# A change to a kernel

A Trainium2 kernel in Tile. Each change is traced through the code before it is run; then its result is given, and at the end why.

## The inputs

From the reference program:

~~~python
D_MODEL = 2048
BATCH = 1
SEQ = 256
DEPTH = 1
DEC_BATCH = 8
DEC_SEQ = 8
PAST_LEN = 1024
PAGE_SIZE = 128
D_CONV = D_MODEL // 2
CONV_WIDTH = 3
HEAD_DIM = 64
N_HEADS = (D_MODEL // 2) // HEAD_DIM
N_KV_HEADS = N_HEADS // 4
GROUP = N_HEADS // N_KV_HEADS
D_ATTN = N_HEADS * HEAD_DIM
D_KV = N_KV_HEADS * HEAD_DIM
WINDOW = 128
NUM_BUCKETS = 32
MAX_DISTANCE = 128
D_FF = -(-8 * D_MODEL // (3 * 256)) * 256
EPS = 1e-6
SPLIT_SIZES = (D_CONV, D_CONV, D_CONV, D_ATTN, D_KV, D_KV, D_MODEL, D_MODEL)
D_IN_PROJ = 3 * D_CONV + D_ATTN + 2 * D_KV + 2 * D_MODEL
kernel_name = 'hybrid_shortconv_swa_sink_decoder_step'
_drawn_inputs = setup_inputs
def setup_inputs(seed: int = 0) -> dict:
    key = jax.random.key(seed)
    ks = jax.random.split(key, 20)
    f32 = jnp.float32
    wc = min(WINDOW, PAST_LEN)
    def nrm(k, shape, scale):
        return jax.random.normal(k, shape, f32) * scale
    return {
        'x_prompt': nrm(ks[0], (BATCH, SEQ, D_MODEL), 1.0),
        'x_sample': nrm(ks[1], (DEC_BATCH, DEC_SEQ, D_MODEL), 1.0),
        'cache_k': nrm(ks[2], (DEPTH, DEC_BATCH, wc, N_KV_HEADS, HEAD_DIM), 1.0),
        'cache_v': nrm(ks[3], (DEPTH, DEC_BATCH, wc, N_KV_HEADS, HEAD_DIM), 1.0),
        'state_conv': nrm(ks[4], (DEPTH, DEC_BATCH, CONV_WIDTH - 1, D_CONV), 1.0),
        'rel_bias': nrm(ks[5], (NUM_BUCKETS, N_HEADS), 0.5),
        'w_in': nrm(ks[6], (DEPTH, D_MODEL, D_IN_PROJ), D_MODEL ** -0.5),
        'w_conv': nrm(ks[7], (DEPTH, CONV_WIDTH, D_CONV), CONV_WIDTH ** -0.5),
        'w_conv_out': nrm(ks[8], (DEPTH, D_CONV, D_MODEL), D_CONV ** -0.5),
        'sinks': nrm(ks[9], (DEPTH, N_HEADS), 0.5),
        'w_attn_out': nrm(ks[10], (DEPTH, D_ATTN, D_MODEL), D_ATTN ** -0.5),
        'w_o': nrm(ks[11], (DEPTH, D_MODEL, D_MODEL), D_MODEL ** -0.5),
        'g_mix': 1.0 + nrm(ks[12], (DEPTH, D_MODEL), 0.02),
        'g_ffn': 1.0 + nrm(ks[13], (DEPTH, D_MODEL), 0.02),
        'w_gate': nrm(ks[14], (DEPTH, D_MODEL, D_FF), D_MODEL ** -0.5),
        'w_up': nrm(ks[15], (DEPTH, D_MODEL, D_FF), D_MODEL ** -0.5),
        'w_down': nrm(ks[16], (DEPTH, D_FF, D_MODEL), D_FF ** -0.5),
        'g_final': 1.0 + nrm(ks[17], (D_MODEL,), 0.02),
    }
def setup_inputs(seed=0):
    import zlib
    import numpy as np
    out = dict(_drawn_inputs(seed))
    spreads = {}
    factors = {'sinks': 8.0, 'g_ffn': 4.149, 'g_final': 2.825}
    for name, (base, spread) in spreads.items():
        noise = np.random.default_rng([zlib.crc32(name.encode()), seed]).standard_normal(out[name].shape)
        drawn = base * np.exp(spread * noise) if base else spread * noise
        out[name] = __import__('jax').numpy.asarray(drawn.astype(out[name].dtype))
    for name, factor in factors.items():
        out[name] = (out[name] * factor).astype(out[name].dtype)
    return out
~~~

## The kernel

This version passes the check below. Parts that the changes do not touch are left out, as marked.

~~~python
import math
from contextlib import ExitStack
import concourse.bass as bass
import concourse.tile as tile
from concourse import mybir
from concourse._compat import with_exitstack
F32 = mybir.dt.float32
F32R = mybir.dt.float32r
AF = mybir.ActivationFunctionType
ALU = mybir.AluOpType
AX = mybir.AxisListType
PSUM = bass.MemoryType.PSUM
D = 2048
TP, NB, TS = 256, 8, 8
T = TP + NB * TS
DC = 1024
NH, NKV, HD, GRP = 16, 4, 64, 4
DKV = NKV * HD
WIN = 128
NBK = 32
FF = 5632
EPS = 1e-6
NEG = -1.0e30
P = 128
KC = D // P
CW = 256
KT = 4
O_B, O_C, O_H, O_Q = 0, DC, 2 * DC, 3 * DC
O_K = O_Q + NH * HD
O_V = O_K + DKV
O_GC = O_V + DKV
O_GA = O_GC + D
EL = 384
TOK = [(0, 128), (128, 128), (256, 64)]
PIECES = (16, 16, 12)
KP = 2
SW = 512
SUMS = ("T1", "T3", "T2", "T4")
@with_exitstack
def hybrid_layer(ctx: ExitStack, tc: tile.TileContext, a: dict, o: list):
# ... lines 41 to 43 left out
    cst = ctx.enter_context(tc.tile_pool(name="cst", bufs=1))
    early = ExitStack()
    wp = ctx.enter_context(tc.tile_pool(name="wp", bufs=3, side="right"))
    wk = [early.enter_context(tc.tile_pool(name="wk", bufs=2, side="right"))]
    more = []
    turn = {"wraw": 0, "whi": 0, "wlo": 0}
    ring = {"wraw": 4, "whi": 3, "wlo": 3}
    acc = ctx.enter_context(tc.tile_pool(name="acc", bufs=4, space=PSUM))
    aux = ctx.enter_context(tc.tile_pool(name="aux", bufs=4, space=PSUM))
    dr = ctx.enter_context(tc.tile_pool(name="dr", bufs=1, space=bass.MemoryType.DRAM))
    def ps_acc(name):
        return acc.tile([P, 512], F32, tag="acc", name=name)
    def ps_aux(name):
        return aux.tile([P, 512], F32, tag="aux", name=name)
    uid = [0]
    def u(s):
        uid[0] += 1
        return f"{s}_{uid[0]}"
    def after(*marks):
        es = ExitStack()
        for m in marks:
            es.enter_context(tc.issue_after(m.ins))
        return es
    UL = TP + 2 + NB * (TS + 2)
    def tmp(tag, name):
        return wk[0].tile([P, UL], F32, tag=tag, name=u(name))
    def ring_tile(tag, shape, dt):
        extra = {"wraw": 2, "whi": 1, "wlo": 1}[tag]
        i = turn[tag]
        turn[tag] = (i + 1) % (ring[tag] + (extra if more else 0))
        if i >= ring[tag]:
            return more[0].tile(shape, dt, tag=tag, name=u(tag), bufs=extra)
        return wp.tile(shape, dt, tag=tag, name=u(tag), bufs=ring[tag])
    def load_block(src, shape, behind=()):
        raw = ring_tile("wraw", shape, F32)
        n = src.shape[-1] // shape[-1]
        nc.sync.dma_start(raw[:, :n, :], src.rearrange("p (k n) -> p k n", k=n))
        hi, lo = ring_tile("whi", shape, F32R), ring_tile("wlo", shape, F32R)
        last["low"] = lo
        with after(*behind):
            split_to(hi[:, :n, :], lo[:, :n, :], raw[:, :n, :])
        return hi, lo
    def split_to(hi, lo, src):
        last["hi"] = nc.scalar.activation(hi, src, AF.Copy)
        last["lo"] = nc.vector.tensor_sub(lo, src, hi.bitcast(F32))
# ... lines 89 to 91 left out
    def tick():
        if side_work[0] is not None:
            with after(*(last[k] for k in ("hi", "lo", "mm") if k in last)):
                next(side_work[0], None)
    def product(wt, xh, xl, name):
        ps = [ps_acc(u(name)) for _ in range(2)]
        k0, nk, n = 0, wt.shape[0] * KT, KT
        for b in range(wt.shape[0]):
# ... lines 100 to 103 left out
            for k, c in order:
                kc = k0 + k
                for i, (w, x) in enumerate(((hi, xh), (hi, xl), (lo, xh))):
                    last["mm"] = nc.tensor.matmul(
                        ps[c][:, :T], w[:, k, c * P:(c + 1) * P], x(kc),
                        start=(kc == 0 and i == 0), stop=(kc == nk - 1 and i == 2),
                    )
            k0 += n
            while pending:
                with after(last["lo"]):
                    pending.pop(0)()
            tick()
        return ps
    def flip(ap):
        *rest, (step, n) = ap.ap
        return bass.AP(ap.tensor, ap.offset + (n - 1) * step, [*rest, (-step, n)])
    NP_ = FF // P // (2 * KP)
    w_s = {
        (n, g, i): dr.tile([P, KP * SW], F32, name=f"{n}_{g}_{i}")
        for n in SUMS for g in range(2) for i in range(NP_)
    }
    marks = cst.tile([1, 200], F32, name="marks")
    pace = cst.tile([1, 1], F32, name="pace")
    paced = [0]
    def at_pace():
        i = paced[0]
        paced[0] += 1
        nc.vector.tensor_copy(marks[:, i:i + 1], last["low"][0:1, 0, 0:1].bitcast(F32))
        return nc.gpsimd.tensor_copy(pace, marks[:, i:i + 1])
    def flat(ap):
        return ap.rearrange("p n -> (p n)").rearrange("(a b) -> a b", b=2048)
    def block(n, g, i):
        return w_s[n, g, i] if n in SUMS else w_d[n][g, i]
    def sum_steps():
        units = []
        k0 = 0
        for nf in PIECES:
            n = nf // (2 * KP)
            units += [(g, i) for g in range(2) for i in range(k0, k0 + n)]
            k0 += n
        stages = []
        for dst, first, second in (
            ("T1", "B11", "B12"), ("T3", "B22", "B12"), ("T2", "T1", "B22"), ("T4", "T2", "B21"),
        ):
            stages += [(dst, first, False), (dst, second, True)]
        for s in range(len(units) + len(stages) - 1):
            for x in reversed(range(len(stages))):
                if 0 <= s - x < len(units):
                    g, i = units[s - x]
                    yield stages[x], g, i
    sums = sum_steps()
    def sum_step():
        step = next(sums, None)
        if step is None:
            return
        (dst, src, add), g, i = step
        p = at_pace()
        with after(p):
            if add:
                nc.gpsimd.dma_start(flat(block(dst, g, i)), flat(block(src, g, i)), accum_op=ALU.add, max_dma_last_dim=8192)
            else:
                nc.gpsimd.dma_start(flat(block(dst, g, i)), flat(block(src, g, i)))
    ident = cst.tile([P, P], F32, name="ident")
    nc.gpsimd.memset(ident, 0.0)
# ... lines 168 to 171 left out
    busy = cst.tile([P, P], mybir.dt.bfloat16, name="busy")
    nc.vector.memset(busy, 1.0)
    ones = cst.tile([P, P], F32, name="ones")
    nc.vector.memset(ones, 1.0)
    st_sb = cst.tile([P, 8, 2 * NB], F32, name="st_sb")
    sink_bc = cst.tile([P, NH], F32, name="sink_bc")
    nsink = cst.tile([P, NH], F32, name="nsink")
    sink_s = cst.tile([P, 1], F32, name="sink_s")
    bias_s = cst.tile([P, WIN + TS], F32, name="bias_s")
    blk = cst.tile([64, NB], F32, name="blk")
    rb = cst.tile([P, T], F32, name="rb")
    rbsq = cst.tile([P, T], F32, name="rbsq")
    rbq = cst.tile([P, T], F32, name="rbq")
    def root_steps(v, s, r, out):
        nc.scalar.activation(r, v, AF.Abs_reciprocal_sqrt)
        nc.vector.scalar_tensor_tensor(s, r, -0.5, r, op0=ALU.mult, op1=ALU.mult)
        nc.vector.tensor_mul(s, s, v)
        nc.vector.scalar_tensor_tensor(out, s, 1.5, r, op0=ALU.add, op1=ALU.mult)
    xp = ctx.enter_context(tc.tile_pool(name="xp", bufs=1))
    xh_t = xp.tile([P, KC, T], F32R, tag="xh", name="xh_t")
    xl_t = xp.tile([P, KC, T], F32R, tag="xl", name="xl_t")
    first = xp.tile([P, 56 + KC * T], F32, tag="hT", name="first")
# ... lines 194 to 198 left out
    e_scr = dr.tile([NH, EL], F32, name="e_scr")
    def xh(kc):
        return xh_t[:, kc, :]
    def xl(kc):
        return xl_t[:, kc, :]
    def in_pair(i, name):
        return product(a["w_in"][i], xh, xl, name)
    zp = ExitStack()
    zz = zp.enter_context(tc.tile_pool(name="zz", bufs=1, side="right"))
    qs = zz.tile([P, 2, NB, GRP * TS], F32, name="qs")
    kT = zz.tile([P, 2, T], F32, name="kT")
    vT = zz.tile([P, 2, T], F32, name="vT")
    vn = [zz.tile([P, DKV], F32, name=f"vn{t}") for t in range(3)]
    pr_p = ExitStack()
    pr = pr_p.enter_context(tc.tile_pool(name="pr", bufs=1, side="right"))
    sp = ExitStack()
    st = sp.enter_context(tc.tile_pool(name="st", bufs=1))
    def x_load(c0, n, eng):
        eng.dma_start(hT[:, c0:c0 + n, :], a["x"][:, 56 + c0 * T:56 + (c0 + n) * T].rearrange("p (k t) -> p k t", k=n))
    nc.scalar.dma_start(first[:, 0:56 + T], a["x"][:, 0:56 + T])
    x_load(1, 1, nc.scalar)
    nc.scalar.activation(ones[0:1, 0:1], ones[0:1, 0:1], AF.Copy)
    wm = ps_aux("wm")
    for _ in range(9):
        nc.tensor.matmul(
            wm.rearrange("p (r n) -> p r n", r=4), busy, busy.unsqueeze(1).to_broadcast([P, 4, P]), start=True, stop=True
        )
    mark = {}
    def x_prep(kc):
        m1 = nc.scalar.activation(xh_t[:, kc, :], hT[:, kc, :], AF.Copy, scale=g_mix[:, kc:kc + 1])
        m2 = nc.vector.scalar_tensor_tensor(
            xl_t[:, kc, :], hT[:, kc, :], g_mix[:, kc:kc + 1], xh_t[:, kc, :].bitcast(F32),
            op0=ALU.mult, op1=ALU.subtract,
        )
        mark[kc] = (m1, m2)
    def square_step(k):
        sq = rbsq if k == 0 else tmp("tc", "sq")[:, :T]
        nc.scalar.activation(sq, hT[:, k, :], AF.Square)
        if k:
            nc.vector.tensor_add(rbsq, rbsq, sq)
    def norm_root(v, out):
        pb = ps_aux(u("pb"))
        nc.tensor.matmul(pb[:, :T], ones, rbsq, start=True, stop=True)
        nc.vector.tensor_scalar(v, pb[:, :T], 1.0 / D, EPS, op0=ALU.mult, op1=ALU.add)
        root_steps(v, rbsq, out, out)
    CK = 2 * DKV
    XA = {0: ((2, 1),), 1: ((3, 1),), 2: ((4, 2),), 3: ((6, 2),), 4: ((8, 2),), 5: ((10, 2),), 6: ((12, 4),)}
    def kv_product(tiles):
        ps = [ps_acc(u("kv")) for _ in range(4)]
        k0 = 0
        for i, n in enumerate(tiles):
# ... lines 250 to 252 left out
            raw = st.tile([P, 1, CK], F32, name=u("raw1")) if n == 1 else ring_tile("wraw", [P, 2, CK], F32)
            for h in range(1 if i else 2):
                hs_ = slice(h * DKV, h * DKV + DKV) if i == 0 else slice(0, CK)
                nc.sync.dma_start(raw[:, :n, hs_], a["w_kv"][:, k0:k0 + n, hs_])
            for c0, cn in XA.get(i, ()):
                x_load(c0, cn, nc.sync)
            hi, lo = ring_tile("whi", [P, 2, CK], F32R), ring_tile("wlo", [P, 2, CK], F32R)
            last["low"] = lo
            if i:
                with after(*mark[k0 + n - 1]):
                    split_to(hi[:, :n, :], lo[:, :n, :], raw[:, :n, :])
            else:
                halves = [slice(h * DKV, h * DKV + DKV) for h in range(2)]
                for h_ in halves:
                    cast = nc.vector.tensor_copy(hi[:, :n, h_], raw[:, :n, h_])
# ... lines 268 to 278 left out
            for k, c, m in steps:
                kc = k0 + k
                w, x = ((hi, xh), (hi, xl), (lo, xh))[m]
                last["mm"] = nc.tensor.matmul(
                    ps[c][:, :T], w[:, k, c * P:(c + 1) * P], x(kc),
                    start=(kc == 0 and m == 0), stop=(kc == KC - 1 and m == 2),
                )
            k0 += n
            tick()
        return ps
    rel = st.tile([NBK, NH], F32, name="rel")
    oh = st.tile([NBK, WIN], F32, name="oh")
    sk = a["sinks"]
    def start_rest():
        for _ in range(3):
# ... lines 294 to 301 left out
        with after(at_pace()):
            nc.gpsimd.dma_start(sink_bc, a["sinks_u"].partition_broadcast(P))
            nc.gpsimd.dma_start(sink_s, bass.AP(sk.tensor, sk.offset, [[1, NH], [0, TS], [1, 1]]))
            nc.gpsimd.dma_start(st_sb, a["state_conv"])
            nc.gpsimd.dma_start(blk, a["c_block"])
        square_step(next(todo))
        yield
        pe_ = ps_aux("pe_")
        nc.tensor.matmul(pe_[:NH, :WIN], rel, oh, start=True, stop=True)
        e_sb = st.tile([NH, EL], F32, name="e_sb")
        nc.vector.memset(e_sb, NEG)
# ... lines 313 to 322 left out
        nc.gpsimd.dma_start(
            bias_s, bass.AP(e_scr.tensor, e_scr.offset + WIN - TS, [[EL, NH], [1, TS], [1, WIN + TS]])
        )
        yield
# ... lines 327 to 329 left out
    def kv_out(c):
        dst = (kT if c < 2 else vT)[:, c % 2, :]
        if c % 2:
            nc.scalar.activation(dst, ps_kv[c][:, :T], AF.Copy)
        else:
            nc.vector.tensor_copy(dst, ps_kv[c][:, :T])
    for c in range(4):
# ... lines 337 to 339 left out
    yy = yp.enter_context(tc.tile_pool(name="yy", bufs=1))
    cv_h = yy.tile([P, 8, T], F32R, name="cv_h")
    cv_l = yy.tile([P, 8, T], F32R, name="cv_l")
    at_h = yy.tile([P, 8, T], F32R, name="at_h")
    at_l = yy.tile([P, 8, T], F32R, name="at_l")
    g18 = yy.tile([P, 8, 2 + 2 * NB], F32, name="g18")
    q_sb = pr.tile([P, 8, TP], F32, name="q_sb")
    def kv_natural(t):
        t0, tn = TOK[t]
        pk = ps_aux(u("pk"))
        for j in range(2):
            nc.tensor.transpose(pk[:tn, j * P:(j + 1) * P], vT[:, j, t0:t0 + tn], ident)
        nc.scalar.activation(vn[t][:tn, :], pk[:tn, 0:DKV], AF.Copy)
        if t == 1:
            nc.gpsimd.dma_start(nv_p[0, 0].rearrange("t h d -> t (h d)"), vn[1])
        elif t == 2:
            nc.gpsimd.dma_start(nv_s[0, :, WIN - TS:WIN].rearrange("b t h d -> b t (h d)"), vn[2][:tn, :])
    def cache_steps():
        for dst, s in ((nk_s, a["cache_k"]), (nv_s, a["cache_v"])):
            for b in range(0, NB, 4):
                yield (
                    dst[0, b:b + 4, 0:WIN - TS].rearrange("b t h d -> b (t h d)"),
                    s[0, b:b + 4, TS:WIN].rearrange("b t h d -> b (t h d)"),
                )
    PARTS = ((0, 0, WIN), (1, WIN, 3 * WIN))
    def bias_load(j, gp):
        bias = pr.tile([P, 4 * 2 * WIN], F32, tag="bias", name=u("bias"), bufs=2)
        bias = bias.rearrange("p (a g k) -> p a g k", a=2, g=2)
        for par in range(2):
            h0 = (2 * j + par) * GRP + gp * 2
            nc.gpsimd.dma_start(
                bias[:, par],
                bass.AP(e_scr.tensor, e_scr.offset + h0 * EL, [[1, P], [EL, 2], [1, 2 * WIN]]),
            )
        return bias
    def prompt_scores(j, gp, bias):
        s = pr.tile([P, 4, 3 * WIN], F32, tag="s", name=u("s"), bufs=1)
        ps0 = [ps_aux(u("ps0")) for _ in range(2)]
        ps1 = [ps_aux(u("ps1")) for _ in range(2)]
        for gi in range(2):
            for par in range(2):
                rows = slice(par * 64, par * 64 + 64)
                nc.tensor.matmul(
                    ps1[par][:, gi * 256:(gi + 1) * 256], q_sb[rows, j * 4 + gp * 2 + gi, WIN:2 * WIN],
                    kT[rows, j, 0:2 * WIN], start=True, stop=True,
                )
        for gi in range(2):
            for par in range(2):
                rows = slice(par * 64, par * 64 + 64)
                nc.tensor.matmul(
                    ps0[par][:, gi * WIN:(gi + 1) * WIN], q_sb[rows, j * 4 + gp * 2 + gi, 0:WIN],
                    kT[rows, j, 0:WIN], start=True, stop=True,
                )
        for par in range(2):
            nc.vector.tensor_add(
                s[:, par * 2:par * 2 + 2, WIN:3 * WIN], ps1[par].rearrange("p (g k) -> p g k", g=2),
                flip(bias[:, par]),
            )
            nc.vector.tensor_add(
                s[:, par * 2:par * 2 + 2, 0:WIN], ps0[par][:, 0:2 * WIN].rearrange("p (g k) -> p g k", g=2),
                flip(bias[:, par, :, 0:WIN]),
            )
        return s
    def prompt_softmax(j, gp, s):
        mx = wk[0].tile([P, 2, 4], F32, tag="mx", name=u("mx"))
        den = wk[0].tile([P, 2, 4], F32, tag="den", name=u("den"))
        es = wk[0].tile([P, 2, 4], F32, tag="es", name=u("es"))
        un = j * 2 + gp
        def heads(t):
            return t[:, un * 4:un * 4 + 4].unsqueeze(1).to_broadcast([P, 2, 4])
        for i, k0, k1 in PARTS:
            nc.vector.tensor_reduce(mx[:, i, :], s[:, :, k0:k1], axis=AX.X, op=ALU.max)
        nc.vector.scalar_tensor_tensor(
            mx, mx, -1.0, heads(nsink), op0=ALU.mult, op1=ALU.min,
        )
        nc.vector.tensor_add(es, heads(sink_bc), mx)
        for i, k0, k1 in PARTS:
            for n in range(4):
                nc.scalar.activation(
                    s[:, n, k0:k1], s[:, n, k0:k1], AF.Exp, bias=mx[:, i, n:n + 1],
                    accum_out=den[:, i, n:n + 1],
                )
        nc.scalar.activation(es, es, AF.Exp)
        return den, es
    def prompt_norm(s, den, es):
        nc.vector.tensor_add(den, den, es)
        nc.vector.reciprocal(den, den)
        for i, k0, k1 in PARTS:
            if i == 0:
                nc.vector.tensor_tensor(
                    s[:, :, k0:k1], s[:, :, k0:k1],
                    den[:, i, :].unsqueeze(2).to_broadcast([P, 4, k1 - k0]), op=ALU.mult,
                )
            else:
                for n in range(4):
                    nc.scalar.activation(s[:, n, k0:k1], s[:, n, k0:k1], AF.Copy, scale=den[:, i, n:n + 1])
    def turn_store(dst, src):
        for rb in range(4):
            nc.gpsimd.dma_start(
                dst[:, rb, :].rearrange("(c i) n -> i c n", i=32), src[rb * 32:rb * 32 + 32]
            )
    def prompt_turn(s):
        tb = pr.tile([P, 4, 3, 4, 32], F32, tag="pt_turn", name=u("pt_turn"), bufs=1)
        nc.vector.transpose(
            tb.rearrange("p c b n i -> p n b c i"), s.rearrange("p n (b c i) -> p n b c i", b=3, c=4)
        )
        d = dr.tile([P, 4, 3 * P], F32, name=u("p_d"))
        turn_store(d, tb.rearrange("p c b n i -> p c (b n i)"))
        return d
    def prompt_back(d):
        pt = pr.tile([P, 4, 3, 4, 32], F32, tag="pT", name=u("pT"), bufs=1)
        nc.gpsimd.dma_start(pt.rearrange("p q b n i -> p q (b n i)"), d)
        return pt
    def prompt_pv(j, gp, pt):
        po = ps_aux(u("po"))
        steps = ((0, 0, 0, True, True), (1, 0, 1, True, False), (1, 1, 2, False, True))
        for b, t, kb, st_, sp_ in steps:
            for par in range(2):
                kv = j * 2 + par
                nc.tensor.matmul(
                    po[par * 64:(par + 1) * 64, b * 256:(b + 1) * 256].rearrange("p (q n) -> p q n", q=4),
                    vn[t][:, kv * HD:(kv + 1) * HD],
                    pt[:, :, kb, par * 2:par * 2 + 2, :].rearrange("p q g i -> p q (g i)"),
                    start=st_, stop=sp_,
                )
        src = po.rearrange("p (q g i) -> p g q i", q=8, g=2)
        ch = j * 4 + gp * 2
        dh = at_h[:, ch:ch + 2, 0:TP].rearrange("p g (q i) -> p g q i", q=8)
        dl = at_l[:, ch:ch + 2, 0:TP].rearrange("p g (q i) -> p g q i", q=8)
        nc.scalar.activation(dh, src, AF.Copy)
        nc.vector.tensor_sub(dl, src, dh.bitcast(F32))
    def prompt_attention():
        units = [(j, gp) for j in range(2) for gp in range(2)]
        bias = {0: bias_load(*units[0])}
        sc, back, pts = {}, {}, {}
        yield
        for i in range(len(units) + 1):
            if i > 0:
                pts[i - 1] = prompt_back(back.pop(i - 1))
            if i < len(units):
                if i + 1 < len(units):
                    bias[i + 1] = bias_load(*units[i + 1])
                sc[i] = prompt_scores(*units[i], bias.pop(i))
            yield
            if i < len(units):
                den, es = prompt_softmax(*units[i], sc[i])
            yield
            if i < len(units):
                prompt_norm(sc[i], den, es)
            yield
            if i < len(units):
                back[i] = prompt_turn(sc.pop(i))
            yield
            if i > 0:
                prompt_pv(*units[i - 1], pts.pop(i - 1))
            yield
    W2 = WIN + TS
    def sample_attention(sm):
        kf = sm.tile([P, NB, 2, W2], F32, name="kf")
        cv = sm.tile([P, NB, DKV], F32, name="cvs")
        s = sm.tile([P, NB, W2], F32, name="s_s")
        for h in range(2):
            bs = slice(h * 4, h * 4 + 4)
            nc.gpsimd.dma_start(kf[:, bs, :, 0:WIN], a["c_keys"][:, bs])
        for h in range(2):
            bs = slice(h * 4, h * 4 + 4)
            nc.gpsimd.dma_start(cv[:, bs, :], a["cache_v"][0, bs].rearrange("b t h d -> t b (h d)"))
        for j in range(2):
            nc.vector.tensor_copy(
                kf[:, :, j, WIN:W2], kT[:, j, TP:T].rearrange("p (b t) -> p b t", b=NB)
            )
        yield
        yield
        for base, n in ((0, 3), (3, 3), (6, 2)):
            ps = ps_aux(u("pss"))
            for c in range(base, base + n):
                o0 = (c - base) * W2
                for kv in range(NKV):
                    j, par = kv // 2, kv % 2
                    rows = slice(par * 64, par * 64 + 64)
                    nc.tensor.matmul(
                        ps[kv * 32:(kv + 1) * 32, o0:o0 + W2], qs[rows, j, c, :], kf[rows, c, j, :],
                        start=True, stop=True,
                    )
            nc.vector.tensor_add(
                s[:, base:base + n, :], ps[:, 0:n * W2].rearrange("p (b k) -> p b k", b=n),
                flip(bias_s).unsqueeze(1).to_broadcast([P, n, W2]),
            )
        yield
        mx = wk[0].tile([P, NB], F32, tag="smx", name="smx")
        den = wk[0].tile([P, NB], F32, tag="sden", name="sden")
        es = wk[0].tile([P, NB], F32, tag="ses", name="ses")
        nc.vector.tensor_reduce(mx, s, axis=AX.X, op=ALU.max)
        nc.vector.tensor_scalar(mx, mx, sink_s, -1.0, op0=ALU.max, op1=ALU.mult)
        nc.vector.tensor_scalar(es, mx, sink_s, None, op0=ALU.add)
        yield
        for b in range(NB):
            nc.scalar.activation(
                s[:, b, :], s[:, b, :], AF.Exp, bias=mx[:, b:b + 1], accum_out=den[:, b:b + 1]
            )
        nc.scalar.activation(es, es, AF.Exp)
        yield
        nc.vector.tensor_add(den, den, es)
        nc.vector.reciprocal(den, den)
        nc.vector.tensor_tensor(s, s, den.unsqueeze(2).to_broadcast([P, NB, W2]), op=ALU.mult)
        pn = sm.tile([P, NB, TS], F32, name="pnew")
        nc.vector.tensor_copy(pn, s[:, :, WIN:W2])
        yield
        tw = sm.tile([P, 4, NB, 32], F32, name="tw")
# ... lines 549 to 551 left out
        tn_ = sm.tile([P, 2, 32], F32, name="tn")
        nc.vector.transpose(tn_, pn.rearrange("p (c b) t -> p c (b t)", c=2))
        d_w = dr.tile([P, 4, NB * 32], F32, name="d_w")
        d_n = dr.tile([64, 4, 32], F32, name="d_n")
# ... lines 556 to 559 left out
        ptw = sm.tile([P, 4, NB, 32], F32, name="ptw")
        nc.gpsimd.dma_start(ptw.rearrange("p r b i -> p r (b i)"), d_w)
        pns = sm.tile([64, P], F32, name="pns")
# ... lines 563 to 565 left out
        ptn = sm.tile([64, NB, P], F32, name="ptn")
        nc.vector.tensor_tensor(
            ptn, pns.unsqueeze(1).to_broadcast([64, NB, P]), blk.unsqueeze(2).to_broadcast([64, NB, P]),
            op=ALU.mult,
        )
        yield
        yield
        pos = [ps_aux(u("spo")) for _ in range(2)]
        for j in range(2):
            for par in range(2):
                kv = j * 2 + par
                nc.tensor.matmul(
                    pos[j][par * 64:(par + 1) * 64, 0:256].rearrange("p (b r) -> p b r", b=NB),
                    vn[2][:64, kv * HD:(kv + 1) * HD], ptn[:, :, kv * 32:(kv + 1) * 32],
                    start=True, stop=False,
                )
        for b in range(NB):
            for j in range(2):
                for par in range(2):
                    kv = j * 2 + par
                    nc.tensor.matmul(
                        pos[j][par * 64:(par + 1) * 64, b * 32:(b + 1) * 32],
                        cv[:, b, kv * HD:(kv + 1) * HD], ptw[:, kv, b, :],
                        start=False, stop=(b == NB - 1),
                    )
            if b % 4 == 3:
                yield
        for j in range(2):
            src = pos[j][:, 0:256].rearrange("p (b g t) -> p g b t", b=NB, g=GRP)
            dh = at_h[:, j * 4:j * 4 + 4, TP:T].rearrange("p g (b t) -> p g b t", b=NB)
            dl = at_l[:, j * 4:j * 4 + 4, TP:T].rearrange("p g (b t) -> p g b t", b=NB)
            nc.scalar.activation(dh, src, AF.Copy)
            nc.vector.tensor_sub(dl, src, dh.bitcast(F32))
        yield
    rooted = []
    def kv_work():
        norm_root(rbq, rb)
        rooted.append(True)
        nc.vector.tensor_scalar(rbq, rb, HD ** -0.5, None, op0=ALU.mult)
        nc.vector.tensor_mul(rbsq, rb, rb)
        yield
        for t in (vT, kT):
            nc.vector.tensor_mul(t, t, rb.unsqueeze(1).to_broadcast([P, 2, T]))
        yield
        for t in range(3):
            kv_natural(t)
        nc.gpsimd.dma_start(k_new, kT)
        yield
    def attention():
        yield from prompt_attention()
        pr_p.close()
        with tc.tile_pool(name="sm", bufs=1, side="right") as sm:
            yield from sample_attention(sm)
    def q_out(j, gp, ps):
        for c in range(2):
            g = gp * 2 + c
            nc.vector.tensor_mul(q_sb[:, j * 4 + g, :], ps[c][:, :TP], rbq[:, :TP])
            nc.vector.tensor_mul(
                qs[:, j, :, g * TS:(g + 1) * TS], ps[c][:, TP:T].rearrange("p (b t) -> p b t", b=NB),
                rbq[:, TP:T].rearrange("p (b t) -> p b t", b=NB),
            )
    held = []
    for j in range(2):
        for gp in range(2):
            ps = in_pair(j * 2 + gp, "q")
            held.append(lambda j=j, gp=gp, ps=ps: q_out(j, gp, ps))
            if rooted:
                pending.extend(held)
                held.clear()
    attended = attention()
    def middle_work():
        n = 0
        while True:
            next(attended, None)
            n += 1
            if n % 2 or n % 16 == 0:
                sum_step()
            yield
    side_work[0] = middle_work()
    for cp in range(4):
# ... lines 646 to 653 left out
        for c in range(2):
            ch = cp * 2 + c
            ue = tmp("tb", "ue")
            us = ue[:, TP + 2:UL].rearrange("p (b t) -> p b t", b=NB)
            nc.gpsimd.memset(ue[:, 0:2], 0.0)
            nc.gpsimd.tensor_copy(us[:, :, 0:2], st_sb[:, ch, :].rearrange("p (b j) -> p b j", b=NB))
            nc.vector.tensor_mul(ue[:, 2:TP + 2], ps[c][:, :TP], c_sb[c][:, :TP])
            nc.vector.tensor_mul(
                us[:, :, 2:], ps[c][:, TP:T].rearrange("p (b t) -> p b t", b=NB),
                c_sb[c][:, TP:T].rearrange("p (b t) -> p b t", b=NB),
            )
            nc.gpsimd.tensor_copy(g18[:, ch, 0:2], ue[:, TP:TP + 2])
            nc.gpsimd.tensor_copy(g18[:, ch, 2:].rearrange("p (b j) -> p b j", b=NB), us[:, :, TS:])
            cv = tmp("tc", "cv")
            n = UL - 2
            nc.scalar.activation(cv[:, :n], ue[:, 0:n], AF.Copy, scale=wcv[:, ch:ch + 1])
            for jj in (1, 2):
                nc.vector.scalar_tensor_tensor(
                    cv[:, :n], ue[:, jj:jj + n], wcv[:, jj * 8 + ch:jj * 8 + ch + 1], cv[:, :n],
                    op0=ALU.mult, op1=ALU.add,
                )
            cs = cv[:, TP + 2:UL].rearrange("p (b t) -> p b t", b=NB)[:, :, 0:TS]
            nc.gpsimd.tensor_tensor(cv[:, :TP], cv[:, :TP], rb[:, :TP], op=ALU.mult)
            nc.gpsimd.tensor_tensor(cs, cs, rb[:, TP:T].rearrange("p (b t) -> p b t", b=NB), op=ALU.mult)
            conv.append((cv, cs))
        ps = in_pair(12 + cp, "B")
        for c in range(2):
            ch = cp * 2 + c
            cv, cs = conv[c]
            t = tmp("td", "bc")
            nc.vector.tensor_mul(t[:, :TP], ps[c][:, :TP], cv[:, :TP])
            nc.vector.tensor_mul(
                t[:, TP:T].rearrange("p (b t) -> p b t", b=NB),
                ps[c][:, TP:T].rearrange("p (b t) -> p b t", b=NB), cs,
            )
            split_to(cv_h[:, ch, :], cv_l[:, ch, :], t[:, :T])
    nc.gpsimd.dma_start(g_new, g18)
    left = sum(1 for _ in attended)
# ... lines 692 to 695 left out
    mm = mp_.enter_context(tc.tile_pool(name="mm", bufs=1, side="right"))
    m_h = mm.tile([P, KC, T], F32R, name="m_h")
    m_l = mm.tile([P, KC, T], F32R, name="m_l")
    def gate_work():
        for dst, src in cache_steps():
            with after(at_pace()):
                nc.gpsimd.dma_start(dst, src)
            yield
            sum_step()
            yield
        while True:
            sum_step()
            yield
# ... lines 709 to 711 left out
    def sum_work(gap):
        while True:
            sum_step()
            for _ in range(gap):
                yield
    side_work[0] = gate_work()
    for mp in range(8):
# ... lines 719 to 727 left out
        for c in range(2):
            nc.vector.tensor_mul(sg["gc", c], ps[c][:, :T], sg["gc", c])
        ps = product(a["w_attn_out"][mp], lambda k: at_h[:, k, :], lambda k: at_l[:, k, :], "ya")
        for c in range(2):
            t = sg["ga", c]
# ... lines 733 to 736 left out
    hp = ctx.enter_context(tc.tile_pool(name="hp", bufs=1))
    rb2 = rbq
    hr = hp.tile([P, 2, D], F32, name="hr")
    hs = hp.tile([P, D], F32, name="hs")
    nc.gpsimd.memset(hs[64:, :], 0.0)
    hh_t = xp.tile([P, KC, T], F32R, tag="xh", name="hh_t")
    hl_t = xp.tile([P, KC, T], F32R, tag="xl", name="hl_t")
    h_d = dr.tile([T, D], F32, name="h_d")
    tp_ = ExitStack()
    turn_pool = tp_.enter_context(tc.tile_pool(name="tp", bufs=1))
    side_work[0] = sum_work(3)
    turned = []
    def h_turn(k):
        if k % 4 == 0:
            turned.append(turn_pool.tile([P, T // 32, 4 * 32], F32, tag="turned", name=u("turned"), bufs=2))
# ... lines 752 to 755 left out
        if k % 4 == 3:
            for q in range(4):
                c0 = q * 512 + (k // 4) * P
                nc.gpsimd.dma_start(
                    h_d[:, c0:c0 + P].rearrange("(b i) n -> i b n", i=32), tb[q * 32:q * 32 + 32]
                )
    for mp in range(8):
        ps = product(a["w_o"][mp], lambda k: m_h[:, k, :], lambda k: m_l[:, k, :], "wo")
        for c in range(2):
            k = mp * 2 + c
            nc.vector.tensor_add(hT[:, k, :], ps[c][:, :T], hT[:, k, :])
            nc.scalar.activation(hh_t[:, k, :], hT[:, k, :], AF.Copy, scale=g_ffn[:, k:k + 1])
            nc.vector.scalar_tensor_tensor(
                hl_t[:, k, :], hT[:, k, :], g_ffn[:, k:k + 1], hh_t[:, k, :].bitcast(F32),
# ... lines 770 to 776 left out
    more.append(ctx.enter_context(tc.tile_pool(name="wx", bufs=1, side="right")))
    wk[0] = ctx.enter_context(tc.tile_pool(name="wk2", bufs=2, side="right"))
    turn.update(wraw=0, whi=0, wlo=0)
    fp = ctx.enter_context(tc.tile_pool(name="fp", bufs=1))
    NK = max(PIECES) // 2
    a_h = fp.tile([P, 7, NK, P], F32R, name="a_h")
    a_l = fp.tile([P, 5, NK, P], F32R, name="a_l")
    sf = fp.tile([P, 8, P], F32, name="sf")
    xf = fp.tile([P, 3, 64], F32, name="xf")
    A_OF = {"P1": 0, "P2": 1, "Q4": 2, "Q5": 3, "P6": 4, "P7": 5, "Q3": 6}
    def staging():
        t = xp.tile([P, KC * T], F32R, tag="hT", name="stage")
        sa = t[:, 0:3 * NK * P].rearrange("p (v k n) -> p v k n", v=3, k=NK)
        al2 = t[:, 3 * NK * P:5 * NK * P].rearrange("p (v k n) -> p v k n", v=2, k=NK)
        return sa, al2
    made = []
    early_q4, held_q4, scales = [], [], []
    def a_parts(kk):
        sa, al2 = made[0]
        nc.vector.tensor_sub(sf[:, 3, :], sf[:, 7, :], sf[:, 2, :])
        nc.vector.tensor_sub(sf[:, 5, :], sf[:, 0, :], sf[:, 7, :])
        nc.vector.tensor_sub(sf[:, 4, :], sf[:, 3, :], sf[:, 0, :])
        nc.vector.tensor_add(sf[:, 6, :], sf[:, 1, :], sf[:, 4, :])
        nc.vector.tensor_sub(xf[:, 2, :], xf[:, 1, :], xf[:, 0, :])
        nc.scalar.activation(a_h[:, :, kk, :], sf[:, 0:7, :], AF.Copy)
        nc.vector.tensor_sub(a_l[:, :, kk, :], sf[:, 0:5, :], a_h[:, 0:5, kk, :].bitcast(F32))
        nc.vector.tensor_sub(al2[:, :, kk, :], sf[:, 5:7, :], a_h[:, 5:7, kk, :].bitcast(F32))
        nc.scalar.activation(sa[:, :, kk, 0:64], xf, AF.Copy)
        nc.vector.tensor_sub(sa[:, :, kk, 64:P], xf, sa[:, :, kk, 0:64].bitcast(F32))
    def a_store(c, ps, g):
        dst = sf[:, 0:8:7, :] if c == 0 else sf[:, 1:3, :]
        nc.vector.tensor_mul(
            dst, ps[:, 0:TP].rearrange("p (t n) -> p t n", t=2), g[:, 0:TP].rearrange("p (t n) -> p t n", t=2)
        )
        nc.vector.tensor_mul(xf[:, c, :], ps[:, TP:T], g[:, TP:T])
    usum = fp.tile([P, SW], F32, name="usum")
    STREAMS = {
# ... lines 814 to 816 left out
    ORDER = (("P1", "P6"), ("P2", "Q5"), ("P7",), ("Q3",), ("Q4",))
    LAST = (("P1", "P6"), ("P2", "P7"), ("Q3",), ("Q5",), ("Q4",))
    SHARED = {"a": ("P1", "P2"), "b": ("P7", "Q3")}
    def merge(prod, b, n1, n2):
        add, sub = nc.vector.tensor_add, nc.vector.tensor_sub
        both = b.unsqueeze(1).to_broadcast([P, 2, SW])
# ... lines 823 to 826 left out
        elif prod == "P1":
            nc.scalar.activation(usum, b, AF.Copy)
            add(hr[:, 0, n1], hr[:, 0, n1], b)
        elif prod == "P6":
# ... lines 831 to 836 left out
        elif prod == "P2":
            add(hr[:, 0, n1], hr[:, 0, n1], b)
        else:
            add(hr[:, 1, n1], hr[:, 1, n1], b)
    def down(g, k0, nk, done):
        sa, al2 = made[0]
        samp, ahead = {}, []
        n1 = slice(g * 2 * SW, (g * 2 + 1) * SW)
        n2 = slice((g * 2 + 1) * SW, (g * 2 + 2) * SW)
        ends = final[0] and g == 1
        for prods in LAST if ends else ORDER:
            bank = {prod: ps_acc(u(prod)) for prod in prods}
            pair = [bank[prods[0]], ps_acc(u("half"))] if ends and prods == ("Q4",) else None
            for prod in prods:
                side = STREAMS[prod][2]
                if side and side not in samp:
                    samp[side] = ps_aux(u("n" + side))
            for i in range(nk // KP):
                if ends and scales and i:
                    with after(last["lo"]):
                        t, ns = scales.pop(0)
                        scaled(hr[:, t, :], ns)
                if ends and prods == ("Q5",) and i == 1:
                    sample_whole(n1, n2)
                elif ends and prods == ("Q5",) and i == 2:
                    sample_root()
                for prod in prods:
                    name, xv, side = STREAMS[prod]
                    v = A_OF[prod]
                    if ahead:
                        hi, lo = ahead.pop(0)
                    else:
                        hi, lo = load_block(block(name, g, k0 // KP + i), [P, KP, SW])
                    if pair:
# ... lines 871 to 873 left out
                        for j, h in order:
                            kk = i * KP + j
                            xh_, xl_ = a_h[:, v, kk, :], a_l[:, v, kk, :]
                            for m, (x, w) in enumerate(((xh_, hi), (xl_, hi), (xh_, lo))):
                                last["mm"] = nc.tensor.matmul(
                                    pair[h][:, 0:256], x, w[:, j, h * 256:h * 256 + 256],
                                    start=(kk == 0 and m == 0), stop=(kk == nk - 1 and m == 2),
# ... lines 881 to 914 left out
            if final[0] and g == 0 and prods in ORDER[1:3]:
                i = len(early_q4)
                if not i:
                    held_q4.append(xp.tile([P, KC * T], F32R, tag="xl", name="held_q4"))
# ... lines 919 to 953 left out
    for piece, nf in enumerate(PIECES):
# ... lines 955 to 971 left out
        if piece == len(PIECES) - 1:
            final[0] = True
            assert next(sums, None) is None
            gt = xp.tile([P, KC * T], F32, tag="xh", name="gt")
# ... lines 976 to 988 left out
        HALF = -0.5 / D
        def gain_loads():
# ... lines 991 to 998 left out
            with after(at_pace()):
                for h in range(2):
# ... lines 1001 to 1003 left out
                    )
        def square(src, dst):
            return nc.scalar.activation(jk[:src.shape[0], :src.shape[-1]], src, AF.Square, accum_out=dst)
        def scaled(y, ns):
            return nc.vector.tensor_mul(y[:, ns], y[:, ns], gfb[:y.shape[0], ns])
        def rows_done(t, ns):
            c = ns.start // SW
            square(hr[:, t, ns], ssf[:, t, c:c + 1])
            scaled(hr[:, t, :], ns)
        def sample_sum(h, n1, n2):
            top, low = slice(h * 64, h * 64 + 64), slice(64 - h * 64, 128 - h * 64)
            ns = (n1, n2)[h]
            nc.gpsimd.dma_start(ysm[top, 0, :], hs[top, ns])
            nc.gpsimd.dma_start(ysm[top, 0, :], hs[low, ns], accum_op=ALU.add)
        def sample_part(g, src):
            square(src, ssf[:, 2, g:g + 1])
            nc.vector.tensor_mul(ysm[:, g, :], src, gs_[:, g, :])
        def sample_whole(n1, n2):
            pz = ps_aux(u("pz"))
            for h, ns in enumerate((n1, n2)):
                nc.tensor.matmul(
                    pz[h * 64:h * 64 + 64, :], sel[:, 0:64], hs[:, ns], start=True, stop=True
                )
            sample_part(1, pz)
# ... lines 1028 to 1043 left out
        def sample_root():
            pz = ps_aux("pzs")
            nc.tensor.matmul(pz[:, 0:2], sel, ssf[:, 2, 0:2], start=True, stop=True)
            r = root(2, pz[:, 0:2])
            ended.append(nc.scalar.activation(ysm[:, 0, :], ysm[:, 0, :], AF.Copy, scale=r))
            ended.append(nc.vector.tensor_scalar(ysm[:, 1, :], ysm[:, 1, :], r, None, op0=ALU.mult))
            ys = y_s.flatten_outer_dims().rearrange("t (g h n) -> t h g n", g=2, h=2)
            for h in range(2):
                nc.gpsimd.dma_start(ys[:, h], ysm[h * 64:h * 64 + 64])
        def before_last(n2):
            c = n2.start // SW
            nc.vector.memset(ssf[:, 1, c - 1:c], 0.0)
            s1 = small[:, 29:30]
            nc.vector.tensor_reduce(s1, ssf[:, 1, :], axis=AX.X, op=ALU.add)
            nc.vector.tensor_scalar(s1, s1, HALF, -0.5 * EPS, op0=ALU.mult, op1=ALU.add)
        def refine(v, s, r):
            first = nc.scalar.activation(r, v, AF.Abs_reciprocal_sqrt, scale=2.0)
            nc.vector.scalar_tensor_tensor(s, r, v, r, op0=ALU.mult, op1=ALU.mult)
            nc.vector.scalar_tensor_tensor(r, s, 1.5, r, op0=ALU.add, op1=ALU.mult)
            return first
        def mean(t, parts):
            s1, v1, s, r = [small[:, 16 + t * 4 + i:17 + t * 4 + i] for i in range(4)]
            nc.vector.tensor_reduce(s1, parts, axis=AX.X, op=ALU.add)
            return nc.vector.tensor_scalar(v1, s1, HALF, -0.5 * EPS, op0=ALU.mult, op1=ALU.add), (v1, s, r)
        def root(t, parts):
            _, vsr = mean(t, parts)
            refine(*vsr)
            return vsr[2]
# ... lines 1072 to 1116 left out
_IN = ['x', 'w_kv', 'w_in', 'w_conv_out', 'w_attn_out', 'w_o', 'w_gate', 'w_up', 'w_down', 'state_conv',
       'c_keys', 'cache_k', 'cache_v', 'rel_bias', 'sinks', 'sinks_u', 'g_final', 'c_onehot', 'c_block']
_OUTS = [(1, TP, D), (NB, TS, D), (1, 1, WIN, NKV, HD), (1, NB, WIN, NKV, HD), (1, NB, WIN, NKV, HD),
         (P, 2, T), (P, 8, 2 + 2 * NB)]
def _blocks(w):
    k, n = w.shape
    return w.reshape(k // (KT * P), KT, P, n // CW, CW).transpose(3, 0, 2, 1, 4).reshape(
        n // CW, k // (KT * P), P, KT * CW)
def _turned(np):
    return np.arange(D).reshape(KC, 4, 32).transpose(1, 0, 2).reshape(D)
# ... lines 1127 to 1154 left out
def _bucket(dist):
    half = NBK // 2
    if dist < half:
        return dist
    return min(half + int(math.log(dist / half) / math.log(WIN / half) * (NBK - half)), NBK - 1)
def _returned(o, np):
    y_p, y_s, nv_p, nk_s, nv_s, k_new, g_new = o
    y_p, y_s = (y.reshape(*y.shape[:-1], 4, KC, 32).swapaxes(-3, -2).reshape(y.shape) for y in (y_p, y_s))
    rows = k_new.transpose(2, 1, 0).reshape(T, NKV, HD)
    nk_s = np.concatenate([nk_s[:, :, :WIN - TS], rows[TP:].reshape(1, NB, TS, NKV, HD)], 2)
    conv = g_new.transpose(2, 1, 0).reshape(2 + 2 * NB, DC)
    return (y_p, y_s, rows[TP - WIN:TP].reshape(1, 1, WIN, NKV, HD), nv_p, conv[:2].reshape(1, 1, 2, DC),
            nk_s, nv_s, conv[2:].reshape(1, NB, 2, DC))
def kernel(**inputs):
# ... lines 1169 to 1182 left out
    for name in _IN:
        v = _np.ascontiguousarray(laid[name])
        arrays[f"in_{name}_dram"] = v
        args[name] = nc.dram_tensor(f"in_{name}_dram", v.shape, _mybir.dt.from_np(v.dtype), kind="ExternalInput").ap()
    for i, shape in enumerate(_OUTS):
        outs.append(nc.dram_tensor(f"out_{i}_dram", shape, F32, kind="ExternalOutput").ap())
# ... lines 1189 to 1193 left out
~~~

## The check

Each version is built for the chip and then run in the instruction-level simulator with its race detector on. The run must end, and the outputs must be finite and agree with the reference within bounds. A version can fail by a data race, a semaphore race, a deadlock, NaN or inf, wrong values, a read of memory that it has not written, or a refusal by the build. The simulator fills memory that was never written with NaN and refuses most reads of bytes that still belong to an earlier tile. Tile gives a tile its slot at its first write; tiles of one tag take their slots in the order in which the code first writes them, while other ready work may be reordered; a deadlock over slots is found when the kernel is built.

## Change 1, to the kernel above

~~~diff
--- before.py
+++ after.py
@@ -374,31 +374,27 @@
         return bias
     def prompt_scores(j, gp, bias):
         s = pr.tile([P, 4, 3 * WIN], F32, tag="s", name=u("s"), bufs=1)
-        ps0 = [ps_aux(u("ps0")) for _ in range(2)]
-        ps1 = [ps_aux(u("ps1")) for _ in range(2)]
-        for gi in range(2):
-            for par in range(2):
-                rows = slice(par * 64, par * 64 + 64)
-                nc.tensor.matmul(
-                    ps1[par][:, gi * 256:(gi + 1) * 256], q_sb[rows, j * 4 + gp * 2 + gi, WIN:2 * WIN],
-                    kT[rows, j, 0:2 * WIN], start=True, stop=True,
-                )
-        for gi in range(2):
-            for par in range(2):
-                rows = slice(par * 64, par * 64 + 64)
-                nc.tensor.matmul(
-                    ps0[par][:, gi * WIN:(gi + 1) * WIN], q_sb[rows, j * 4 + gp * 2 + gi, 0:WIN],
-                    kT[rows, j, 0:WIN], start=True, stop=True,
-                )
+        wide = [ps_aux(u("wide")) for _ in range(2)]
+        slim = ps_aux(u("slim"))
+        def score(par, b, gi):
+            rows = slice(par * 64, par * 64 + 64)
+            n = (b + 1) * WIN
+            c0 = gi * n if b else (par * 2 + gi) * n
+            nc.tensor.matmul(
+                (wide[par] if b else slim)[:, c0:c0 + n], q_sb[rows, j * 4 + gp * 2 + gi, b * WIN:(b + 1) * WIN],
+                kT[rows, j, 0:n], start=True, stop=True,
+            )
+        for step in ((0, 1, 0), (1, 0, 0), (1, 0, 1), (0, 1, 1), (1, 1, 0), (0, 0, 0), (1, 1, 1), (0, 0, 1)):
+            score(*step)
         for par in range(2):
             nc.vector.tensor_add(
-                s[:, par * 2:par * 2 + 2, WIN:3 * WIN], ps1[par].rearrange("p (g k) -> p g k", g=2),
+                s[:, par * 2:par * 2 + 2, WIN:3 * WIN], wide[par].rearrange("p (g k) -> p g k", g=2),
                 flip(bias[:, par]),
             )
-            nc.vector.tensor_add(
-                s[:, par * 2:par * 2 + 2, 0:WIN], ps0[par][:, 0:2 * WIN].rearrange("p (g k) -> p g k", g=2),
-                flip(bias[:, par, :, 0:WIN]),
-            )
+        nc.vector.tensor_add(
+            s[:, :, 0:WIN], slim.rearrange("p (n k) -> p n k", n=4),
+            flip(bias.rearrange("p a g k -> p (a g) k")[:, :, 0:WIN]),
+        )
         return s
     def prompt_softmax(j, gp, s):
         mx = wk[0].tile([P, 2, 4], F32, tag="mx", name=u("mx"))
@@ -474,25 +470,25 @@
         sc, back, pts = {}, {}, {}
         yield
         for i in range(len(units) + 1):
+            if i > 1:
+                prompt_pv(*units[i - 2], pts.pop(i - 2))
             if i > 0:
                 pts[i - 1] = prompt_back(back.pop(i - 1))
             if i < len(units):
                 if i + 1 < len(units):
                     bias[i + 1] = bias_load(*units[i + 1])
                 sc[i] = prompt_scores(*units[i], bias.pop(i))
+                yield
+                den, es = prompt_softmax(*units[i], sc[i])
+                yield
+                prompt_norm(sc[i], den, es)
+                yield
+                back[i] = prompt_turn(sc.pop(i))
+                yield
             yield
-            if i < len(units):
-                den, es = prompt_softmax(*units[i], sc[i])
-            yield
-            if i < len(units):
-                prompt_norm(sc[i], den, es)
-            yield
-            if i < len(units):
-                back[i] = prompt_turn(sc.pop(i))
-            yield
-            if i > 0:
-                prompt_pv(*units[i - 1], pts.pop(i - 1))
-            yield
+        yield
+        prompt_pv(*units[-1], pts.pop(len(units) - 1))
+        yield
     W2 = WIN + TS
     def sample_attention(sm):
         kf = sm.tile([P, NB, 2, W2], F32, name="kf")
@@ -588,8 +584,7 @@
                         cv[:, b, kv * HD:(kv + 1) * HD], ptw[:, kv, b, :],
                         start=False, stop=(b == NB - 1),
                     )
-            if b % 4 == 3:
-                yield
+        yield
         for j in range(2):
             src = pos[j][:, 0:256].rearrange("p (b g t) -> p g b t", b=NB, g=GRP)
             dh = at_h[:, j * 4:j * 4 + 4, TP:T].rearrange("p g (b t) -> p g b t", b=NB)
~~~

### Trace

1. The diff, hunk by hunk.
- Hunk 1, `prompt_scores`: four `aux` tiles (`ps0[0..1]`, `ps1[0..1]`) become three (`wide[0]`, `wide[1]`, `slim`). The eight score matmuls are reordered, and the two narrow adds into `s[:, :, 0:WIN]` become one add out of `slim`. It touches pool `aux` (bufs=4), `q_sb`, `kT`, `bias` and `s`.
- Hunk 2, `prompt_attention`: `prompt_pv` of a unit moves to the top of trip i+2, with the last one after the loop, and the yields are regrouped. It touches tags `pT` (bufs=1), `pt_turn`, `s`, `bias` (bufs=2) and `aux` (`po`).
- Hunk 3, `sample_attention`: two yields inside the `b` loop become one yield after it. It touches `pos[0..1]` and the yield count.

2. The eight matmuls, run by hand. `score(par, b, gi)` takes its operands from `rows = slice(par * 64, par * 64 + 64)`. With `n = (b + 1) * WIN` and `c0 = gi * n if b else (par * 2 + gi) * n`:
- 1, (0,1,0): rows 0-63, `wide[0]` columns 0:256.
- 2, (1,0,0): rows 64-127, `slim` 256:384.
- 3, (1,0,1): rows 64-127, `slim` 384:512.
- 4, (0,1,1): rows 0-63, `wide[0]` 256:512.
- 5, (1,1,0): rows 64-127, `wide[1]` 0:256.
- 6, (0,0,0): rows 0-63, `slim` 0:128.
- 7, (1,1,1): rows 64-127, `wide[1]` 256:512.
- 8, (0,0,1): rows 0-63, `slim` 128:256.

Every column of the three tiles is written once, inside 512 fp32 columns. The stationary operand is `[64, 128]`, so each output covers all 128 partitions, which is all four quadrants.

3. Do the values match the old ones? `wide[par]` receives the same operands and columns as `ps1[par]`. `slim` holds head slot `par * 2 + gi` at columns `(par * 2 + gi) * 128`. `slim.rearrange("p (n k) -> p n k", n=4)` gives slot n = par*2+gi, the index that `s[:, par * 2:par * 2 + 2, ...]` used before. `bias` is a `[P, 1024]` tile viewed as `p a g k` with steps 512, 256 and 1. Since 512 = 2 × 256, `(a g)` merges into one dim of step 256 and count 4. The slice `0:WIN` and `flip` then reverse 128 elements of each head, as before. The new add has one PSUM input and one SBUF input on VectorE, the same operand mix as the wide add beside it. The mapping is right.

4. Do four `start=True` matmuls in `slim` spoil each other? The Trainium skill, page "PSUM — Partial Sum Buffer", states that a first matmul clears the written-bits of the bank and leaves the data alone. Each of matmuls 2, 3, 6 and 8 has `start=True, stop=True` and overwrites its own columns, and nothing accumulates in `slim`. The data of all four survives to the add, so this suspicion closes.

5. Does one bank now take writes from two row tiles? Before the change, `ps0[par]` and `ps1[par]` were each written only from rows `par * 64 : par * 64 + 64`, which gave one row tile per PSUM tile. After it, `slim` is one tile of one bank. Matmuls 2 and 3 write it from the row tile at partition 64, and matmuls 6 and 8 from the row tile at partition 0. The same PSUM page states that different row tiles cannot access one bank at the same time and that software has to synchronise them. It also reports that two such writes into one bank and quadrant were measured to raise the collision error, and that a different address in the bank does not help. The disjoint columns of step 2 therefore give no protection.

6. What orders matmul 3 (rows 64-127) against matmul 6 (rows 0-63)? Tile serialises two different engines on a bank, but gives two TensorE instructions queue order only, and that is not enough across row tiles. The new code contains no wait, and no VectorE read of `slim` falls between the two, because the only read comes after matmul 8. Between them stand matmul 4 (rows 0-63, `wide[0]`) and matmul 5 (rows 64-127, `wide[1]`).

The step order looks chosen so that matmul 5 shares a row tile with 3 and matmul 4 shares one with 6. The Trainium skill, page "TensorE: Matmul & The Clock Gate", states that matmuls start and end in program order and that matmuls on distinct row groups run at the same time, starting a few nanoseconds apart. In-order start and end does not say that 3 has finished writing when 6 begins. That two intervening matmuls always cover the drain of 3 is a timing argument, and the Trainium skill does not say that it holds. `product`, where these instructions are interleaved through `tick`, is partly left out. All eight matmuls are traced within one `next`, so no printed line places a wait among them. The pair is unordered, first in unit (0, 0) and again in each of the other three units.

7. Slots of `aux`, four in all. In trip 2, `po` of unit 0 is written first and released by the copy and the subtraction into `at_h` and `at_l`. Then `wide[0]`, `slim` and `wide[1]` are first written in that order, which makes four live tiles at most. Every reader of an earlier tile is traced before the write that needs its slot. No cycle forms.

8. Tag `pT` with bufs=1. Trip 1 loads `pts[0]`. Trip 2 runs `prompt_pv` on `pts.pop(0)` and only then loads `pts[1]`. Trips 3 and 4 repeat this for units 1 and 2, and trip 4 loads `pts[3]`, which the call after the loop consumes. Each reader precedes the next write of the slot. `back.pop(i - 1)` was filled by `prompt_turn` in trip i−1, and `s` is read by the transpose before the next scores write it. All four units reach `at_h` before the generator ends and `pr_p.close()` runs.

9. Yield counts. The old prompt part has 1 + 5 × 5 = 26 yields. The new one has 1 + 4 × 5 + 1 + 2 = 24. The sample part loses one more, so three in total. `left = sum(1 for _ in attended)` drains whatever remains, and the lines after it, where `left` may be checked, are left out. `sum_step` in `middle_work` is counted by ticks and does not depend on these yields. In hunk 3 the flags and the order of the `pos` matmuls are unchanged, and they now run without interleaved work.

10. Forecast. Values, written-bits, slots and the moved `prompt_pv` all close on printed lines. The remaining fault is the bank of `slim`, written from both row tiles with nothing but queue order between matmuls 2-3 and 6, 8. The spacing of the steps leaves a chance that the check accepts the order through the intervening matmuls. The expected first failure is a PSUM bank conflict, reported as a data race in the first call of `prompt_scores`.

Verdict before the run: it fails with a data race (chance of passing: 36 in 100).

### Result

The version failed with a data race.

~~~text
PsumBankConflict: PSUM bank conflict (core 0): PE WRITE(slim_123_1197) and the earlier PE WRITE(slim_123_1197) both use PSUM bank 6, partitions 0-31, and nothing orders them: the earlier instruction is PE instruction #653 and engine PE is only synchronized with PE instructions through #578. PSUM collision: two Tensor Engine matmuls from different row tiles (stationary operands at SBUF partitions 64 and 0, tiling mode 64x128) write the same PSUM bank quadrant (partitions 0-127 and 0-127) without ordering. The PE array runs different row tiles of one tiling mode concurrently; on trn2 this is NRT error 1004 (PSUM_COLLISION) at 4 or more fp32 columns per matmul and silently wrong sums at 1-2 columns.
Prior Instruction I-1200 :  PE Matmult out=[dt.float32@slim_123_1197_set+384:[[512, 128], [1, 128]]] in=[dt.float32@kT_191_set+40960:[[640, 64], [1, 128]], dt.float32@q_sb_560_set+131328:[[2048, 64], [1, 128]]] start_tensor_calc=True stop_tensor_calc=True tile_size=(64, 128) tile_position=(64, 0) 
Current Instruction I-1203 :  PE Matmult out=[dt.float32@slim_123_1197_set:[[512, 128], [1, 128]]] in=[dt.float32@kT_191_set:[[640, 64], [1, 128]], dt.float32@q_sb_560_set:[[2048, 64], [1, 128]]] start_tensor_calc=True stop_tensor_calc=True tile_size=(64, 128) tile_position=(0, 0) 
~~~

## Trying a fix

Steps 5 and 6 found this fault. I-1200, writing `slim` at +384 from `tile_position=(64, 0)`, is matmul 3. I-1203, writing at column 0 from `(0, 0)`, is matmul 6. PE is synchronized only through #578, before #653. Each row tile needs its own `slim`.

~~~diff
--- before.py
+++ after.py
@@ -376,11 +376,11 @@
         s = pr.tile([P, 4, 3 * WIN], F32, tag="s", name=u("s"), bufs=1)
         wide = [ps_aux(u("wide")) for _ in range(2)]
-        slim = ps_aux(u("slim"))
+        slim = [ps_aux(u("slim")) for _ in range(2)]
         def score(par, b, gi):
             rows = slice(par * 64, par * 64 + 64)
             n = (b + 1) * WIN
-            c0 = gi * n if b else (par * 2 + gi) * n
+            c0 = gi * n
             nc.tensor.matmul(
-                (wide[par] if b else slim)[:, c0:c0 + n], q_sb[rows, j * 4 + gp * 2 + gi, b * WIN:(b + 1) * WIN],
+                (wide if b else slim)[par][:, c0:c0 + n], q_sb[rows, j * 4 + gp * 2 + gi, b * WIN:(b + 1) * WIN],
                 kT[rows, j, 0:n], start=True, stop=True,
             )
@@ -392,8 +392,9 @@
                 flip(bias[:, par]),
             )
-        nc.vector.tensor_add(
-            s[:, :, 0:WIN], slim.rearrange("p (n k) -> p n k", n=4),
-            flip(bias.rearrange("p a g k -> p (a g) k")[:, :, 0:WIN]),
-        )
+        for par in range(2):
+            nc.vector.tensor_add(
+                s[:, par * 2:par * 2 + 2, 0:WIN], slim[par][:, 0:2 * WIN].rearrange("p (g k) -> p g k", g=2),
+                flip(bias[:, par, :, 0:WIN]),
+            )
         return s
     def prompt_softmax(j, gp, s):
~~~

Each score bank now belongs to one row tile, while the new matmul order and the moved `prompt_pv` stay. The `aux` need returns to four score tiles plus an earlier `po`; `slim[0]`, first written last, can wait for `po`, whose readers are traced before it. Every narrow column read is written. The remaining risk is a second fault, hidden by the first, in the moved yields or a left-out check on `left`. Chance of passing: 88 in 100.

The patched version passed the check.

The pass confirms that one `slim` per row tile removes the conflict, and the patched version was not run on a chip. The patch cures the fault. It gives up the three-tile packing and the single narrow add, and `aux` again holds four score tiles per unit. The new matmul order and the moved `prompt_pv` and yields stay. They passed together with the patch, so none is proven alone.

## Why change 1 failed

The deciding rule stands in the message and in the Trainium skill, page "PSUM — Partial Sum Buffer", which agree: matmuls from different row tiles of one tiling mode may not write one bank and quadrant without synchronisation, whatever their columns. Before the change, `ps0[par]` gave each row tile its own bank.

By the skill page, such overlapping writes raise error 1004 on a chip at 4 or more columns, and these have 128. Whether the two intervening matmuls prevent the overlap in practice is not run.

The trace in hindsight. Steps 5 and 6 decided it, and both hold. The result settles the doubt of steps 6 and 10: the check does not accept the two intervening matmuls into `wide` as an order. It does not settle the timing on a chip. Step 6 leaned on the partly left-out `product` and step 9 on the lines after `left`, and both said so. The closures of steps 3 and 4 were not tested for the shared `slim`, since the first run stopped at the conflict and the patched version splits that tile. The absence of a slot cycle in step 7 was tested, since a deadlock over slots is found at the build, and the changed version was built and reached the simulator. The moves of steps 8 and 9 are in the patched version, which passed. The trace named no second fault, and none appeared.

To carry over. When PSUM tiles are merged, list the operand start partition of every matmul that writes the merged bank. Matmuls from different row tiles of one tiling mode that write one quadrant of one bank need separate PSUM tiles, or a real wait or an explicit drain between them; disjoint columns and other matmuls placed between them do not order the writes. Different quadrants of one bank do not conflict: `sample_attention` writes `ps[kv * 32:(kv + 1) * 32, ...]` from both row tiles, each `kv` in its own quadrant.
